# A change to a kernel

A Trainium2 kernel in raw Bass. Each change is traced through the code before it is run; then its result is given, and at the end why.

## The inputs

From the reference program:

~~~python
D_MODEL = 1024
BATCH = 1
SEQ = 1024
DEPTH = 2
DEC_BATCH = 1
DEC_SEQ = 32
PAST_LEN = 512
CHUNK = 64
QBLOCK = 128
N_A = DEPTH // 2
N_B = DEPTH - N_A
H_A = 8
DK_A = D_MODEL // (2 * H_A)
DV_A = D_MODEL // H_A
QK_A = H_A * DK_A
V_A = H_A * DV_A
IN_A = 2 * QK_A + 2 * V_A + 2 * H_A
H_B = 8
HD_B = D_MODEL // (2 * H_B)
K_B = H_B * 2 * HD_B
V_B = H_B * 2 * HD_B
Q_B = H_B * 2 * HD_B
D_FF = 4 * D_MODEL
EPS = 1e-6
NEG_INF = -1e30
kernel_name = 'yoco_mlstm_diffattn_stream_step'
_drawn_inputs = setup_inputs
def setup_inputs(seed: int = 0) -> dict:
    key = jax.random.key(seed)
    ks = jax.random.split(key, 32)
    def nrm(k, shape, scale):
        return jax.random.normal(k, shape, jnp.float32) * scale
    return {
        'x_prompt': nrm(ks[0], (BATCH, SEQ, D_MODEL), 1.0),
        'x_sample': nrm(ks[1], (DEC_BATCH, DEC_SEQ, D_MODEL), 1.0),
        'cache_k': nrm(ks[2], (DEC_BATCH, PAST_LEN, H_B, 2, HD_B), 1.0),
        'cache_v': nrm(ks[3], (DEC_BATCH, PAST_LEN, H_B, 2 * HD_B), 1.0),
        'state_c': nrm(ks[4], (N_A, DEC_BATCH, H_A, DK_A, DV_A), 0.5),
        'state_n': nrm(ks[5], (N_A, DEC_BATCH, H_A, DK_A), 0.5),
        'state_m': nrm(ks[6], (N_A, DEC_BATCH, H_A), 1.0),
        'w_in_a': nrm(ks[7], (N_A, D_MODEL, IN_A), D_MODEL ** -0.5),
        'b_i_a': nrm(ks[8], (N_A, H_A), 0.1),
        'b_f_a': 3.0 + nrm(ks[9], (N_A, H_A), 0.5),
        'g_h_a': 1.0 + nrm(ks[10], (N_A, V_A), 0.02),
        'w_out_a': nrm(ks[11], (N_A, V_A, D_MODEL), V_A ** -0.5),
        'g_kv': 1.0 + nrm(ks[12], (D_MODEL,), 0.02),
        'w_kv': nrm(ks[13], (D_MODEL, K_B + V_B), D_MODEL ** -0.5),
        'w_q_b': nrm(ks[14], (N_B, D_MODEL, Q_B), D_MODEL ** -0.5),
        'lambda_q1': nrm(ks[15], (N_B, HD_B), 0.1),
        'lambda_k1': nrm(ks[16], (N_B, HD_B), 0.1),
        'lambda_q2': nrm(ks[17], (N_B, HD_B), 0.1),
        'lambda_k2': nrm(ks[18], (N_B, HD_B), 0.1),
        'g_sub_b': 1.0 + nrm(ks[19], (N_B, V_B), 0.02),
        'w_o_b': nrm(ks[20], (N_B, V_B, D_MODEL), V_B ** -0.5),
        'g_mix_pre': 1.0 + nrm(ks[21], (DEPTH, D_MODEL), 0.02),
        'g_mix_post': 1.0 + nrm(ks[22], (DEPTH, D_MODEL), 0.02),
        'g_ffn_pre': 1.0 + nrm(ks[23], (DEPTH, D_MODEL), 0.02),
        'g_ffn_post': 1.0 + nrm(ks[24], (DEPTH, D_MODEL), 0.02),
        'w_up': nrm(ks[25], (DEPTH, D_MODEL, D_FF), D_MODEL ** -0.5),
        'w_down': nrm(ks[26], (DEPTH, D_FF, D_MODEL), D_FF ** -0.5),
    }
def setup_inputs(seed=0):
    import zlib
    import numpy as np
    out = dict(_drawn_inputs(seed))
    spreads = {}
    factors = {'g_h_a': 3.607,
     'g_kv': 2.857,
     'lambda_k2': 3.9,
     'g_sub_b': 5.544,
     'g_mix_post': 2.903,
     'g_ffn_pre': 3.21,
     'g_ffn_post': 3.373}
    for name, (base, spread) in spreads.items():
        noise = np.random.default_rng([zlib.crc32(name.encode()), seed]).standard_normal(out[name].shape)
        drawn = base * np.exp(spread * noise) if base else spread * noise
        out[name] = __import__('jax').numpy.asarray(drawn.astype(out[name].dtype))
    for name, factor in factors.items():
        out[name] = (out[name] * factor).astype(out[name].dtype)
    return out
~~~

## The kernel

This version passes the check below. Parts that the changes do not touch are left out, as marked.

~~~python
from contextlib import ExitStack
import math
import concourse.bass as bass
from concourse import mybir
F32 = mybir.dt.float32
F32R = mybir.dt.float32r
ALU = mybir.AluOpType
ACT = mybir.ActivationFunctionType
AX = mybir.AxisListType.X
P = 128
D = 1024
KB = D // P
SEQ, DEC = 1024, 32
T = SEQ + DEC
NG = 3
G = T // NG
# ... lines 17 to 20 left out
NT = SEQ // P
NCH = NT + 1
# ... lines 23 to 27 left out
LAM_INIT = 0.8 - 0.6 * math.exp(-0.3)
# ... lines 29 to 47 left out
GAINS = ["mix_pre0", "mix_pre1", "mix_post0", "mix_post1", "ffn_pre0", "ffn_pre1", "ffn_post0", "ffn_post1",
         "kv", "h", "sub"]
R_U, R_INTER, R_G, R_EM, R_LI, R_LF, R_M, R_FC = range(8)
def stream_step(nc, x_prompt, x_sample, cache_k, cache_v, state_c, state_n, state_m, w_in, b_i, b_f, g_h, w_out,
# ... lines 52 to 54 left out
    with ExitStack() as ctx:
        def sb(name, shape, dt=F32, scope=ctx):
            return scope.enter_context(nc.sbuf_tensor(name, shape, dt))
        sems = {}
        def sem(name):
            if name not in sems:
                sems[name] = ctx.enter_context(nc.semaphore(name))
            return sems[name]
        X = sb("X", [P, KB, T])
        XH = sb("XH", [P, KB, T], F32R)
        XL = sb("XL", [P, KB, T], F32R)
        WR = sb("WR", [P, 2, D])
        WH = sb("WH", [P, 2, D], F32R)
        WL = sb("WL", [P, 2, D], F32R)
        RB = sb("RB", [P, T])
        STG = sb("STG", [P, 2, T])
        SQ = sb("SQ", [P, T])
        TV = sb("TV", [P, 3, NCH])
        ident = sb("ident", [P, P])
        ones = sb("ones", [P, 1])
        GN = sb("GN", [P, len(GAINS) * KB])
        lam = sb("lam", [P, 8])
# ... lines 77 to 80 left out
        with ExitStack() as sc:
            KK = sb("KK", [P, 2, NKEY], F32, sc)
            VV = sb("VV", [P, 2, 13, P], F32, sc)
            QQ = sb("QQ", [P, 2, T], F32, sc)
            CK = sb("CK", [P, 4, P], F32, sc)
            with ExitStack() as under:
                OT = sb("OT", [P, 2, NCH, P], F32, under)
            P0 = sb("P0", [P, 3, D], F32, sc)
            P1 = sb("P1", [P, 2, D], F32, sc)
            TT = sb("TT", [P, 2, KB, P], F32, sc)
            OC = sb("OC", [P, 2, NCH, P], F32, sc)
            SQS = sb("SQS", [P, NCH, P], F32, sc)
            AS = sb("AS", [P, 6, 4], F32, sc)
            SM = sb("SM", [P, 2, 2, NCH], F32, sc)
            HS = sb("HS", [P, 4, NCH], F32, sc)
            MA = sb("MA", [P, P], F32, sc)
            MB = sb("MB", [P, P], F32, sc)
# ... lines 98 to 104 stand in the diff
            HH = sb("HH", [P, 4, T], F32R, sc)
            HL = sb("HL", [P, 4, T], F32R, sc)
            with ExitStack() as under:
                OUTA = sb("OUTA", [P, 3, D], F32, under)
            with ExitStack() as under:
                STG2 = sb("STG2", [P, 2, T], F32, under)
            MT = sb("MT", [P, 2, G], F32, sc)
            M2 = sb("M2", [P, 2, G], F32, sc)
        with ExitStack() as sc:
            WG = sb("WG", [P, KB, 16], F32, sc)
            WGH = sb("WGH", [P, KB, 40], F32R, sc)
            WGL = sb("WGL", [P, KB, 40], F32R, sc)
# ... lines 117 to 123 stand in the diff
            KN = sb("KN", [P, 4 * P], F32, sc)
            VC = sb("VC", [P, H, DV + 1], F32, sc)
            DT = sb("DT", [P, H, LC], F32, sc)
            SD = sb("SD", [P, H, LC], F32, sc)
            QI = sb("QI", [P, NPAIR, LC], F32, sc)
            CB = sb("CB", [P, NPAIR, DV + 1], F32, sc)
# ... lines 130 to 134 left out
        SN = SQ[:, 0:H * DV].rearrange("p (h e) -> p h e", h=H)
        with ExitStack() as sc:
            OG = sb("OG", [P, 4, T], F32, sc)
        PS = ctx.enter_context(nc.psum_tensor("PS", [P, 8, 512], F32))
        def gcol(name, k):
            j = GAINS.index(name) * KB
            return GN[:, j + k:j + k + 1] if isinstance(k, int) else GN[:, bass.ds(k + j, 1)]
        def grp(g):
            return slice(g * G, (g + 1) * G)
# ... lines 144 to 159 left out
        def y_half(t, b):
            row = OUTA[:, t, :] if t < 3 else WR[:, t - 3, :] if t < 5 else OUTB[0:P if t < NT else DEC, t - 5, :]
            return row[:, 512 * b:512 * b + 512]
        block = ctx.enter_context(nc.Block())
        w_in2, w_out2 = w_in[0], w_out[0]
        def weight_cols(w, c):
            return w[:, bass.ds(c * P, P)].rearrange("(k p) n -> p k n", p=P)
        def barrier(e, n):
# ... lines 168 to 174 stand in the diff
                self.sample = isinstance(i, int) and self.n == NT
                self.L = DEC if self.sample else LC
                self.f = slice(0, self.L)
                self.cols = slice(SEQ, T) if self.sample else bass.ds(self.n * LC, LC)
                self.state = CS if self.sample else CB
# ... lines 180 to 221 left out
                return P0[self.f, self.third, 0:self.keys]
            def second_map(self):
                return P1[self.f, self.par, 0:self.keys]
        FILL = (2, 3, 4, 5, 6, 7)
        TAKE = (4, 6, 8)
# ... lines 227 to 233 stand in the diff
                 "b3": ("y0", "y1", "y2")}
        STATS["b2"] = STATS["b0"]
        UNITS_AT = {"b0": 3, "b1": 4, "b2": 3}
        def stat(name, what):
            return 6 * BOUNDS[name] + STATS[name].index(what)
        def pieces(g):
            return [(3 * g + p, g * G + p * P, min(P, G - p * P)) for p in range(3)]
        class Items:
            def __init__(self, name):
                self.b, self.mlp = BOUNDS[name], name in MLP_BOUND
                if self.mlp:
                    self.order = [(o, g) for g in range(NG) for o in range(KB)]
                else:
                    self.order = [(o, g) for o in range(4) for g in range(NG)]
# ... lines 248 to 252 left out
            def whole(self, g):
                return self.adds(self.order.index((KB - 1, g)))
            def reuse(self, i):
                o, g = self.order[i]
                return self.adds(self.order.index((o - 2, g))) if o > 2 else None
# ... lines 258 to 262 left out
                return [j for j in js if j >= 0]
            def rest(self):
                return range(self.steps(23)[-1] + 1, 24)
            def at(self, n):
                return self.first + (n if self.mlp else n // 2)
# ... lines 268 to 294 stand in the diff
            def load_cols(w, u0, n, i0=0):
                with sp.Fori(i0, n // 2) as i:
                    for s in range(2):
                        load(2 * i + (u0 + s), s, weight_cols(w, 2 * i + s))
            def load_mlp(l, u0):
                up = w_up[l]
                down = w_down[l]
                with sp.Fori(0, FFG) as j:
                    for m in range(4):
                        load(8 * j + (u0 + m), m % 2, weight_cols(up, 4 * j + m))
                    for d in range(4):
                        src = down[bass.ds(j * 512, 512), 256 * d:256 * d + 256].rearrange("(k p) n -> p k n", p=P)
                        load(8 * j + (u0 + 4 + d), d % 2, src, 4)
# ... lines 308 to 311 left out
            def chunk_loads(C, N, N2):
                sp.wait_ge(sem("c_kw"), C.n + 1)
                sp.dma_start(DT[:, :, N.f], gate_s[0][:, N.cols].unsqueeze(0).to_broadcast([P, H, N.L]))\
                    .then_inc(sem("dt_in"), 16)
                sp.wait_ge(sem("c_num"), C.n + 1)
                for a in range(2):
                    sp.dma_start(QI[64 * a:64 * a + 64, :, N.f],
                                 gate_s[1].rearrange("(p a) t -> a p t", a=2)[a][:, N.cols].unsqueeze(0)
                                 .to_broadcast([64, NPAIR, N.L])).then_inc(sem("qi_in"), 16)
                if N2 is not None:
                    sp.wait_ge(sem("c_scores"), C.n + 1)
                    sp.dma_start(CH[:, N2.par, :, N2.f], proj_s[0:16, :, N2.cols].rearrange("b p t -> p b t"))\
                        .then_inc(sem(f"ch_in{N2.par}"), 16)
                    sp.wait_ge(sem("c_turned"), N.n + 1)
                    sp.dma_start(RC[:, :, N2.f], rows[0:H, 2:4, N2.cols]).then_inc(sem("rc_in"), 16)
# ... lines 327 to 338 left out
            for t in range(NCH):
                sp.wait_ge(sem("y_out_a"), t + 1 + min(t + 1, 5))
                if t >= 5:
                    sp.wait_ge(sem("y_out_d"), t - 4)
                for b in range(2):
                    dst = y_t[t] if t < NT else y_sample[0]
                    sp.dma_start(dst[:, 512 * b:512 * b + 512], y_half(t, b)).then_inc(sem("y_st"), 16)
            sp.wait_ge(sem("y_st"), 32 * NCH)
        @block.tensor
        def _(pe):
            mm_done, bank_free, w_lo = sem("mm_done"), sem("bank_free"), sem("w_lo")
            def three(out, lh, ll, rh, rl, start, stop):
                pe.matmul(out, lh, rh, start=start, stop=False)
                pe.matmul(out, lh, rl, start=False, stop=False)
                return pe.matmul(out, ll, rh, start=False, stop=stop)
            def unit(s, w_count, g0, behind=None):
                pe.wait_ge(w_lo, w_count)
                for g in range(NG):
                    bank = PS[:, 3 * s + g, 0:G]
                    pe.wait_ge(bank_free, g0 + (g + 1))
                    for k in range(KB):
                        ws = slice(k * P, k * P + P)
                        mm = three(bank, WH[:, s, ws], WL[:, s, ws], XH[:, k, grp(g)], XL[:, k, grp(g)],
                                   k == 0, k == KB - 1)
                    mm.then_inc(mm_done, 1)
                    if behind is not None:
                        behind(g)
# ... lines 366 to 369 left out
            def first_pair(u0, g0, split, n=2, behind=None):
                pe.wait_ge(w_lo, u0 + n)
                pe.wait_ge(bank_free, g0 + 3 * n)
                for k in range(KB):
                    pe.wait_ge(sem("x_lo"), KB * SPLITS[split] + k + 1)
                    ws = slice(k * P, k * P + P)
                    for s in range(n):
                        for g in range(NG):
                            mm = three(PS[:, 3 * s + g, 0:G], WH[:, s, ws], WL[:, s, ws], XH[:, k, grp(g)],
                                       XL[:, k, grp(g)], k == 0, k == KB - 1)
                            if k == KB - 1:
                                mm.then_inc(mm_done, 1)
# ... lines 382 to 412 left out
            def spread_first():
                pe.wait_ge(sem("n0_pow"), 1)
                for t in range(NCH):
                    L = P if t < NT else DEC
                    if t == NT:
                        pe.wait_ge(sem("rb"), 1)
                    mm = pe.matmul(PS[:, 6 + t // 4 % 2, (t % 4) * P:(t % 4) * P + L],
                                   TV[0:L, 2, t:t + 1].to_broadcast([L, P]), ident[0:L, 0:L], start=True, stop=True)
# ... lines 421 to 453 stand in the diff
            unit(0, FILL0, 3 * (FILL0 - 1))
            def turn_in(C):
                pe.wait_ge(sem(f"ch_in{C.par}"), 16 * C.half + 16)
                pe.wait_ge(sem("rc_in"), 16 * C.n + 16)
                pe.wait_ge(sem("c_hn"), 4 * C.n + 4)
                pe.wait_ge(sem("c_qn"), 4 * C.n + 4)
                pe.wait_ge(sem("c_y"), C.n + 1)
                for b in range(4):
                    pe.transpose(PS[C.f, 6, b * P:b * P + P], CH[:, C.par, 4 + b, C.f], ident[:, :])
                for b in range(H):
                    pe.transpose(PS[C.f, b // 4, (b % 4) * P:(b % 4) * P + P], CH[:, C.par, 8 + b, C.f], ident[:, :])
                pe.transpose(PS[C.f, 2, 496:496 + H], RC[:, 0, C.f], ident[0:H, 0:H])
                pe.transpose(PS[C.f, 2, 496 + H:512], RC[:, 1, C.f], ident[0:H, 0:H]).then_inc(sem("c_turned"), 1)
# ... lines 467 to 510 left out
            def fill(C, g):
                s = (C.par + 1) % 2
                pe.wait_ge(w_lo, C.n + (FILL0 + 1))
                pe.wait_ge(bank_free, 3 * C.n + (RING + 3 * FILL0 + g))
                for k in range(KB):
                    ws = slice(k * P, k * P + P)
                    mm = three(PS[:, 7, 0:G], WH[:, s, ws], WL[:, s, ws], XH[:, k, grp(g)], XL[:, k, grp(g)],
                               k == 0, k == KB - 1)
                mm.then_inc(mm_done, 1)
# ... lines 520 to 531 left out
            pe.sem_inc(sem("c_hT"), 1)
# ... lines 533 to 544 left out
            def out_last(name, u0, g0):
                for u in (2, 3):
                    unit(u % 2, u0 + u + 1, g0 + 3 * u)
                for g in range(NG):
                    for u in range(4, KB):
                        t = 4 * g + u - 4
                        if g == 0:
                            pe.wait_ge(w_lo, u0 + u + 1)
                        pe.wait_ge(bank_free, g0 + 12 + t + 1)
# ... lines 554 to 561 left out
                        mm.then_inc(mm_done, 1)
# ... lines 563 to 565 left out
            def boundary(name, u0, g0):
                b, nu = BOUNDS[name], UNITS_AT[name]
                for g in range(NG):
                    for s in range(nu):
                        if g == 0:
                            pe.wait_ge(w_lo, u0 + s + 1)
                        pe.wait_ge(bank_free, g0 + nu * g + s + 1)
                        for k in range(KB):
                            if s == 0:
                                pe.wait_ge(sem("bx_lo"), 24 * b + 8 * g + k + 1)
                            ws = slice(k * P, k * P + P)
# ... lines 577 to 592 left out
                        mm.then_inc(mm_done, 1)
# ... lines 594 to 602 left out
            def mlp(l, u0, g0):
                def group(j, first=False):
                    for m in range(4 if first else 0, 4):
                        unit(m % 2, 8 * j + (u0 + m + 1), 36 * j + (g0 + 3 * m))
                    for d in range(4):
                        s = d % 2
                        pe.wait_ge(w_lo, 8 * j + (u0 + 5 + d))
                        for b in range(2):
                            for g in range(NG):
                                pe.wait_ge(bank_free, 36 * j + (g0 + 12 + 6 * d + 3 * b + g + 1))
                                for k in range(4):
# ... lines 614 to 616 left out
                                    ws = slice(k * 256 + b * P, k * 256 + b * P + P)
# ... lines 618 to 626 left out
                for g in range(NG):
                    for d in range(4):
                        for b in range(2):
# ... lines 630 to 633 left out
                            for k in range(4):
                                if d == 0 and b == 0:
                                    pe.wait_ge(sem("h_lo"), 12 * j + (96 * l + 3 * k + g + 1))
                                if d < 2:
                                    ws = slice(k * 256 + b * P, k * 256 + b * P + P)
# ... lines 639 to 668 left out
            for k in range(KB):
                ws = slice(k * P, k * P + P)
# ... lines 671 to 718 left out
            def att_values(t, first):
# ... lines 720 to 724 left out
                if t.sample:
                    pe.sem_inc(sem("sample_step"), 1)
# ... lines 727 to 730 left out
            def att_out(h, hp, r, taken):
# ... lines 732 to 734 left out
                if r == 2:
                    pe.sem_inc(sem("sample_step"), 1)
# ... lines 737 to 741 left out
            def att_fill(q, t):
# ... lines 743 to 746 left out
                if i0 == 0:
                    pe.wait_ge(sem("kc_in"), t.h + 1)
                    pe.wait_ge(w_lo, 2 * q + (U_Q + t.hp + 2))
                if i0 % 24 == 0:
                    pe.wait_ge(bank_free, 6 * q + (RING + unit0 + g))
                for k in range((i0 % 24) // 3, (i0 % 24) // 3 + 4):
                    ws = slice(k * P, k * P + P)
                    mm = three(PS[:, 7, 0:G], WH[:, s, ws], WL[:, s, ws], XH[:, k, grp(g)], XL[:, k, grp(g)],
                               k == 0, k == KB - 1)
                if i0 % 24 == 12:
                    mm.then_inc(mm_done, 1)
# ... lines 758 to 763 left out
            def att_turn_of_loop(q, first=False, last=False):
                for m in range(TPT + (3 if last else 0)):
# ... lines 766 to 776 left out
                    if not (first and m < 3):
                        o = Tile(q, m - 3)
                        if m < TPT and t.i in OUT_ROUND and not (first and t.hp == 0):
                            pe.wait_ge(sem("a_otc"), 3 * t.h + (OUT_ROUND.index(t.i) - 2))
# ... lines 781 to 793 left out
            def out_rows(t):
                L = P if t < NT else DEC
                pe.wait_ge(sem("x_new"), 72 + 8 * (-(-(t * P + L) // G)))
# ... lines 797 to 814 left out
        def _(act):
            mm_done, bank_free, w_hi = sem("mm_done"), sem("bank_free"), sem("w_hi")
            def split_hi(s, u2, g):
                act.wait_ge(sem(f"w_in{s}"), 16 * u2 + 16)
                if g is not None:
                    act.wait_ge(mm_done, g)
                act.activation(WH[:, s, :], WR[:, s, :], ACT.Copy).then_inc(w_hi, 1)
            def split_spare(e, u2, g, mlp):
                act.wait_ge(sem(f"w_in{e % 2}"), 16 * u2 + 16)
                act.wait_ge(mm_done, g)
                act.activation(spare(e, mlp)[0], raw_in(e % 2), ACT.Copy).then_inc(w_hi, 1)
            def take_first():
                for b, c in enumerate((slice(0, 512), slice(512, SEQ), slice(SEQ, T))):
                    act.wait_ge(sem("n0_spread"), b + 1)
                    act.activation(RB[:, c], PS[:, 6 + b % 2, 0:c.stop - c.start], ACT.Copy).then_inc(sem("rb"), 1)
            def take_rms(name, what):
                act.wait_ge(sem("tok_spread"), stat(name, what) + 1)
                act.activation(RB[:, grp(int(what[1]))], PS[:, 6, 0:G], ACT.Copy).then_inc(sem("rb"), 1)
            def square(it, i, freed):
# ... lines 834 to 837 left out
                else:
                    act.wait_ge(mm_done, freed - RING + i + 1)
                if it.reuse(i) is not None:
                    act.wait_ge(sem("yq_add"), it.reuse(i))
                act.activation(SQ[:, grp(g)] if o == 0 else STG[:, o % 2, grp(g)], Y[:, o, grp(g)] if it.mlp else ps,
                               ACT.Square).then_inc(sem("squared"), 1)
                if not it.mlp:
                    act.activation(Y[:, o, grp(g)], ps, ACT.Copy).then_inc(bank_free, 1)
            def x_step(name, j, pre):
                b, g, k = BOUNDS[name], j // KB, j % KB
                act.wait_ge(sem("x_new"), 24 * b + j + 1)
                act.activation(XH[:, k, grp(g)], X[:, k, grp(g)], ACT.Copy, scale=gcol(pre, k)).then_inc(sem("bx_hi"), 1)
# ... lines 850 to 853 left out
            def last_pass(name, pre, freed, u0, done):
# ... lines 855 to 866 left out
                for j in it.rest() if pre else ():
                    if j == (8 if it.mlp else 15):
                        split_spare(0 if it.mlp else 2, u0 // 2 + 1, 0, False)
                    if j == 10 and it.mlp:
                        split_spare(1, u0 // 2 + 1, 0, False)
                    for n, what in ((10, "y2"), (13, "x0"), (20, "x1")) if it.mlp else ((16, "y2"), (21, "x1")):
# ... lines 873 to 911 stand in the diff
            def stored_unit(i, s, n3, dst):
                act.wait_ge(bank_free, n3 + (RING + 3))
                store(s, dst, STG[:, s, :])
                split_hi(s, i + 1, n3 + 3)
            split_hi(1, 0, None)
# ... lines 917 to 919 left out
            act.activation(tmp, tmp, ACT.Exp, scale=-1.0).then_inc(sem("g_exp"), 1)
# ... lines 921 to 924 left out
            act.activation(tmp, m_, ACT.Exp, scale=-1.0).then_inc(sem("g_fin"), 1)
# ... lines 926 to 929 left out
            act.dma_start(m_prompt[0].rearrange("b h -> h b"), rows[0:H, R_M, SEQ - 1:SEQ]).then_inc(sem("m_st"), 16)
            act.dma_start(m_sample[0].rearrange("b h -> h b"), rows[0:H, R_M, T - 1:T]).then_inc(sem("m_st"), 16)
# ... lines 932 to 948 left out
            def load_inter(C):
                for a in range(2):
                    act.dma_start(QI[64 * a:64 * a + 64, :, C.f],
                                  gate_s[1].rearrange("(p a) t -> a p t", a=2)[a][:, C.cols].unsqueeze(0)
                                  .to_broadcast([64, NPAIR, C.L])).then_inc(sem("qi_in"), 16)
# ... lines 954 to 964 left out
            def chunk_in(C):
                act.wait_ge(sem("c_turned"), C.n + 1)
                act.activation(KN[C.f, :], PS[C.f, 6, :], ACT.Copy, scale=K_SCALE).then_inc(sem("c_kn"), 1)
# ... lines 968 to 974 left out
            def chunk_out(C):
                act.wait_ge(sem("c_num"), C.n + 1)
                act.wait_ge(sem("c_hT"), C.n + 1)
                for a in range(2):
                    act.activation(HN[C.f, a:6:2, :], PS[C.f, a, 0:3 * (DV + 1)].rearrange("p (h e) -> p h e", h=3)[:, :, 0:DV],
                                   ACT.Copy).then_inc(sem("c_hn"), 1)
                for a in range(2):
                    act.activation(HN[C.f, 6 + a, :], PS[C.f, 2 + 3 * a, 0:DV], ACT.Copy).then_inc(sem("c_hn"), 1)
# ... lines 983 to 985 left out
                for a in range(2):
                    act.activation(C.number(2)[:, 6 + a:7 + a], PS[C.f, 2 + 3 * a, DV:DV + 1], ACT.Copy).then_inc(sem("c_qn"), 1)
                act.wait_ge(sem("c_hn"), 4 * C.n + 8)
                act.activation(SN[C.f, :, :], HN[C.f, :, :], ACT.Square).then_inc(sem("c_sn"), 1)
# ... lines 990 to 994 left out
            act.sem_inc(sem("c_hn"), 4)
            act.sem_inc(sem("c_qn"), 4)
# ... lines 997 to 1026 left out
            for k in range(KB):
# ... lines 1028 to 1030 left out
                act.activation(XH[:, k, :], Y[:, k, :], ACT.Copy).then_inc(sem("x_hi"), 1)
# ... lines 1032 to 1049 left out
            def mlp(l, u0, g0):
                def half(j, n, m, g):
                    act.wait_ge(bank_free, RING + 36 * j + (g0 + n + 1))
                    act.activation(HH[:, m, grp(g)], MT[:, n % 2, :], ACT.Square).then_inc(sem("h_hi"), 1)
# ... lines 1054 to 1169 left out
                            .then_inc(sem("x_hi"), 1)
# ... lines 1171 to 1174 left out
                            act.wait_ge(sem("x_lo"), KB * SPLITS["wo"] + k - 1)
# ... lines 1176 to 1180 left out
            def att_exp(t, m, first):
# ... lines 1182 to 1186 left out
                act.activation(t.first_map() if m == 0 else t.second_map(), t.score(m), ACT.Exp, bias=t.number(m),
                               accum_out=t.total(m)).then_inc(sem("a_exp"), 1)
            def att_out(h, r, dst):
                act.wait_ge(sem("a_oT"), 3 * h + (r + 1))
                c = slice(512 * r, min(512 * r + 512, T))
                act.activation(dst[:, c], PS[:, 6, 0:c.stop - c.start], ACT.Copy).then_inc(sem("a_otc"), 1)
# ... lines 1193 to 1222 left out
            act.activation(XH[:, KB - 2, :], OTS, ACT.Copy, scale=gcol("sub", KB - 2)).then_inc(sem("x_hi"), 1)
            att_square(H - 1, 1)
            act.wait_ge(sem("x_lo"), KB * SPLITS["wo"] + KB - 2)
# ... lines 1226 to 1228 left out
            act.activation(XH[:, KB - 1, :], OTL, ACT.Copy, scale=gcol("sub", KB - 1)).then_inc(sem("x_hi"), 1)
# ... lines 1230 to 1242 left out
        def _(dve):
            mm_done, bank_free, w_hi, w_lo = sem("mm_done"), sem("bank_free"), sem("w_hi"), sem("w_lo")
            def split_lo(s, u1):
                dve.wait_ge(w_hi, u1)
                dve.tensor_tensor(WL[:, s, :], WR[:, s, :], WH[:, s, :].bitcast(F32), ALU.subtract).then_inc(w_lo, 1)
            def split_spare(e, u1, mlp):
                dve.wait_ge(w_hi, u1)
                hi, lo = spare(e, mlp)
                dve.tensor_tensor(lo, raw_in(e % 2), hi.bitcast(F32), ALU.subtract).then_inc(w_lo, 1)
# ... lines 1252 to 1259 left out
            def step_lo(name, j, pre):
                g, k = j // KB, j % KB
                dve.wait_ge(sem("bx_hi"), 24 * BOUNDS[name] + j + 1)
                dve.scalar_tensor_tensor(XL[:, k, grp(g)], X[:, k, grp(g)], gcol(pre, k), XH[:, k, grp(g)].bitcast(F32),
                                         ALU.mult, ALU.subtract).then_inc(sem("bx_lo"), 1)
            def x_step(name, j, post, pre):
# ... lines 1266 to 1268 left out
                for b in range(0 if k == 0 else k + 1, min(k + 2, KB)):
                    dve.tensor_tensor(Y[:, b, grp(g)], Y[:, b, grp(g)], RB[:, grp(g)], ALU.mult).then_inc(sem("y_scaled"), 1)
# ... lines 1271 to 1289 left out
            def first_take(n):
# ... lines 1291 to 1293 left out
                dve.wait_ge(mm_done, G_KV + n + 1)
                dve.tensor_tensor(kv_stage(s)[:, grp(g)], PS[:, n % 6, 0:G], RB[:, grp(g)], ALU.mult).then_inc(bank_free, 1)
            def last_pass(name, post, pre, done, u0):
# ... lines 1297 to 1299 left out
                for i in range(it.first, 24):
                    o, g = it.order[i]
                    if it.mlp:
                        dve.wait_ge(mm_done, done + i + 1)
                        y = Y[:, o, grp(g)]
                        dve.tensor_tensor(y, y, PS[:, i % 6, 0:G], ALU.add).then_inc(bank_free, 1)
# ... lines 1306 to 1335 left out
            def x_lo(k, gain, name):
                dve.wait_ge(sem("x_hi"), KB * SPLITS[name] + k + 1)
                if gain is None:
                    dve.tensor_tensor(XL[:, k, :], Y[:, k, :], XH[:, k, :].bitcast(F32), ALU.subtract)\
                        .then_inc(sem("x_lo"), 1)
                    return
                src = X[:, k, :] if name != "wo" else STG[:, k % 2, :] if k < KB - 2 else OTS if k < KB - 1 else OTL
                dve.scalar_tensor_tensor(XL[:, k, :], src, gcol(gain, k), XH[:, k, :].bitcast(F32),
                                         ALU.mult, ALU.subtract).then_inc(sem("x_lo"), 1)
            dve.memset(TV[:, :, :], 1.0)
            dve.memset(half[:, :], -0.5)
            dve.memset(mean_eps[:, 0:1], 1.0 / P)
# ... lines 1348 to 1357 stand in the diff
                dve.wait_ge(sem("wg_hi"), 2)
# ... lines 1359 to 1388 stand in the diff
                ins.then_inc(sem("lam"), 1)
                dve.wait_ge(sem("lam"), link[0])
            dve.wait_ge(sem("consts"), 16 * 7)
            ln(dve.tensor_tensor(lam_in[:, 0, :], lam_in[:, 0, :], lam_in[:, 1, :], ALU.mult))
            ln(dve.tensor_tensor(lam_in[:, 2, :], lam_in[:, 2, :], lam_in[:, 3, :], ALU.mult))
            ln(dve.reduce_sum(lam[:, 0:1], lam_in[:, 0, :], AX))
            ln(dve.reduce_sum(lam[:, 1:2], lam_in[:, 2, :], AX))
            dve.wait_ge(sem("rst"), 1)
            dve.wait_ge(sem("rb"), 3)
            for g in range(NG):
                dve.wait_ge(sem("gates_mm"), g + 1)
                dve.tensor_tensor(rows[0:H, R_LI, grp(g)], PS[0:H, 5 - g, 0:G], RB[0:H, grp(g)], ALU.mult)\
# ... lines 1401 to 1403 left out
            def take(s, g, n):
                dve.wait_ge(mm_done, n)
# ... lines 1406 to 1451 left out
            dve.sem_inc(sem("c_y"), 2)
# ... lines 1453 to 1461 left out
            def inter(C):
# ... lines 1463 to 1466 left out
                dve.tensor_tensor(QI[:, :, C.f], CH[:, C.par, 0:4, C.f], QI[:, :, C.f], ALU.mult).then_inc(sem("c_qi"), 1)
# ... lines 1468 to 1473 left out
            def weighted(C):
                dve.wait_ge(sem("c_scores"), C.n + 1)
                dve.wait_ge(sem("c_dt"), 8 * C.n + 8)
                for a in range(2):
                    dve.scalar_tensor_tensor(SD[C.f, a:H:2, C.f], PS[C.f, 3 + a, 0:4 * C.L].rearrange("p (h t) -> p h t", h=4),
                                             K_SCALE, DT[C.f, a:H:2, C.f], ALU.mult, ALU.mult).then_inc(sem("c_sd"), 1)
# ... lines 1480 to 1504 left out
            def normed(C):
                dve.wait_ge(sem("c_pow"), C.n + 1)
                cl(C, 8, dve.tensor_tensor(C.number(7), C.number(6), C.number(3), ALU.mult))
                dve.tensor_tensor(HN[C.f, :, :], HN[C.f, :, :], C.number(7).unsqueeze(2).to_broadcast([C.L, H, DV]),
                                  ALU.mult).then_inc(sem("c_hs"), 1)
# ... lines 1510 to 1513 left out
            def take_o(C, g):
# ... lines 1515 to 1517 left out
                dve.wait_ge(mm_done, 3 * C.n + (3 * FILL0 + g + 1))
                dve.tensor_tensor(STG[:, s, grp(g)], PS[:, 7, 0:G], RB[:, grp(g)], ALU.mult).then_inc(bank_free, 1)
# ... lines 1520 to 1718 left out
            dve.wait_ge(sem("x_lo"), KB * SPLITS["wo"] + KB)
# ... lines 1720 to 1731 left out
            pool.memset(ident[:, :], 0.0).then_inc(sem("ident"), 1)
            pool.wait_ge(sem("ident"), 1)
            pool.affine_select(out=ident[:, :], in_=ident[:, :], compare_op=ALU.not_equal, fill=1.0, base=0,
                               pattern=[[-1, P]], channel_multiplier=1).then_inc(sem("ident"), 1)
# ... lines 1736 to 1823 left out
~~~

## The check

Each version is built for the chip and then run in the instruction-level simulator with its race detector on. The run must end, and the outputs must be finite and agree with the reference within bounds. A version can fail by a data race, a semaphore race, a deadlock, NaN or inf, wrong values, a read of memory that it has not written, or a refusal by the build. The simulator fills memory that was never written with NaN and refuses most reads of bytes that still belong to an earlier tile. The race detector takes semaphore waits and drains, with what follows from them, as order. Queue order serves between TensorE's matmuls and transposes, except in the row-tile case below; on another engine it does not order a compute instruction's write after an earlier compute instruction's read, whatever the distance. It also counts as data races, when nothing orders them, two engines on one PSUM bank and 32-partition quadrant, reads included; two matmuls from different row tiles of one tiling mode into one bank and quadrant; and two Pool instructions in which different Q7 cores both read or both write the same 16 partitions, the cores being counted from each operand's start partition. A wait on an engine's compute instruction covers its earlier compute instructions. Most reads of SBUF or PSUM bytes last written under another tensor's name are refused, padding included.

## Change 1, to the kernel above

~~~diff
--- before.py
+++ after.py
@@ -98,7 +98,7 @@
         OTS, OTL = SQ[:, :], STG[:, 0, :]
         Y = sb("Y", [P, KB, T])
         rows = Y
-        XG = Y[:, :, :].rearrange("p k t -> p (k t)")[:, 0:2 * D].rearrange("p (j b t) -> p j b t", j=2, b=KB)
+        XT = Y[:, :, :].rearrange("p k t -> p (k t)")[:, 0:NT * D].rearrange("p (j n) -> p j n", j=NT)
         with ExitStack() as sc:
             with ExitStack() as under:
                 OUTB = sb("OUTB", [P, 4, D], F32, under)
@@ -117,7 +117,7 @@
             RST = sb("RST", [H, T], F32, sc)
             gain_rows = sb("gain_rows", [len(GAINS) * KB, P], F32, sc)
             lam_in = sb("lam_in", [P, 4, DK], F32, sc)
-            XT = sb("XT", [P, 4, D], F32, sc)
+            XS = sb("XS", [DEC, D], F32, sc)
         with ExitStack() as sc:
             CH = sb("CH", [P, 2, 16, LC], F32, sc)
             RC = sb("RC", [H, 2, LC], F32, sc)
@@ -168,7 +168,6 @@
             e.drain().then_inc(sem("phase"), 1)
             e.wait_ge(sem("phase"), 4 * n)
         PHASES = ["load"]
-        WEIGHTS_AT = 5
         class Chunk:
             def __init__(self, i, m):
                 self.n, self.par, self.half = 2 * i + m, m % 2, i + m // 2
@@ -227,7 +226,7 @@
         OUT_ROUND = (6, 7, 8)
         ATT_SET = 8
         PH = {n: i + 1 for i, n in enumerate(PHASES)}
-        SPLITS = {n: i for i, n in enumerate(["h", "n2", "wo"])}
+        SPLITS = {n: i for i, n in enumerate(["n0", "h", "n2", "wo"])}
         BOUNDS = {n: i for i, n in enumerate(["b0", "b1", "b2", "b3"])}
         MLP_BOUND = ("b1", "b3")
         STATS = {"b0": ("y0", "y1", "x0", "y2", "x1", "x2"), "b1": ("y0", "y1", "y2", "x0", "x1", "x2"),
@@ -268,27 +267,22 @@
         @block.sync
         def _(sp):
             gains_in, consts = sem("gains_in"), sem("consts")
+            x_t = x_prompt[0].rearrange("(t p) n -> t p n", p=P)
+            for t in range(NT):
+                sp.dma_start(XT[:, t, :], x_t[t]).then_inc(sem(f"x_in{t}"), 16)
+            sp.dma_start(XS[:, :], x_sample[0]).then_inc(sem(f"x_in{NT}"), 16)
+            sp.dma_start(WR[:, 0, :].rearrange("p (k n) -> p k n", k=KB), weight_cols(w_in2, 0)).then_inc(sem("w_in0"), 16)
+            sp.dma_start(WG[:, :, :], w_in2[:, 3072:3088].rearrange("(k p) n -> p k n", p=P)).then_inc(sem("wg_in"), 16)
             for j, (w, r) in enumerate([(g_mix_pre, 0), (g_mix_post, 16), (g_ffn_pre, 32), (g_ffn_post, 48)]):
                 sp.dma_start(gain_rows[r:r + 16, :], w.rearrange("l (k p) -> (l k) p", p=P)).then_inc(gains_in, 16)
             sp.dma_start(gain_rows[64:72, :], g_kv.rearrange("(k p) -> k p", p=P)).then_inc(gains_in, 16)
             sp.dma_start(gain_rows[72:80, :], g_h.rearrange("l (k p) -> (l k) p", p=P)).then_inc(gains_in, 16)
             sp.dma_start(gain_rows[80:88, :], g_sub.rearrange("l (k p) -> (l k) p", p=P)).then_inc(gains_in, 16)
-            x_t = x_prompt[0].rearrange("(t p) n -> t p n", p=P)
-            for j in range(4):
-                sp.dma_start(XT[:, j, :], x_t[j]).then_inc(sem(f"x_in{j}"), 16)
-            for s in range(2):
-                sp.dma_start(WR[:, s, :].rearrange("p (k n) -> p k n", k=KB),
-                             weight_cols(w_in2, s)).then_inc(sem(f"w_in{s}"), 16)
-            sp.dma_start(WG[:, :, :], w_in2[:, 3072:3088].rearrange("(k p) n -> p k n", p=P)).then_inc(sem("wg_in"), 16)
+            sp.dma_start(WR[:, 1, :].rearrange("p (k n) -> p k n", k=KB), weight_cols(w_in2, 1)).then_inc(sem("w_in1"), 16)
             for j, v in enumerate([b_i, b_f, state_m[0]]):
                 sp.dma_start(bg[:, j:j + 1], v.rearrange("l h -> h l")).then_inc(consts, 16)
             for j, v in enumerate([lq1, lk1, lq2, lk2]):
                 sp.dma_start(lam_in[:, j, :], v.to_broadcast([P, DK])).then_inc(consts, 16)
-            for t in range(4, NCH):
-                sp.wait_ge(sem("x_turned"), t - 3)
-                sp.wait_ge(sem("x_sumsq"), t - 3)
-                sp.dma_start(XT[:, t % 4, :] if t < NT else XT[0:DEC, 0, :], x_t[t] if t < NT else x_sample[0])\
-                    .then_inc(sem(f"x_in{t % 4}"), 16)
             def load(w, s, src, k=KB):
                 sp.wait_ge(sem("w_lo"), w - 1)
                 sp.dma_start(WR[:, s, :].rearrange("p (k n) -> p k n", k=k), src).then_inc(sem(f"w_in{s}"), 16)
@@ -421,33 +415,38 @@
                     if t % 4 == 3 or t == NT:
                         mm.then_inc(sem("n0_spread"), 1)
             barrier(pe, PH["load"])
+            pe.wait_ge(sem("ident"), 2)
+            for t in range(NCH):
+                L = P if t < NT else DEC
+                src = XT[:, t, :] if t < NT else XS[:, :]
+                pe.wait_ge(sem(f"x_in{t}"), 16)
+                if t >= 4:
+                    pe.wait_ge(sem("x_cp"), t - 3)
+                for b in range(KB):
+                    mm = pe.transpose(PS[:, 2 * (t % 4) + b // 4, (b % 4) * L:(b % 4 + 1) * L], src[:, b * P:b * P + P],
+                                      ident[0:L, 0:L])
+                mm.then_inc(sem("x_turned"), 1)
             pe.wait_ge(sem("gains_in"), 16 * 7)
-            pe.wait_ge(sem("ident"), 2)
-            pe.transpose(PS[:, 7, 0:88], gain_rows[:, :], ident[0:88, 0:88]).then_inc(sem("gains_turned"), 1)
-            with pe.Fori(0, NT // 4) as i:
-                for j in range(4):
-                    pe.wait_ge(sem(f"x_in{j}"), 16 * i + 16)
-                    pe.wait_ge(sem("x_cp_a"), 4 * i + (j + 1))
-                    pe.wait_ge(sem("x_cp_d"), 4 * i + (j + 1))
-                    for b in range(KB):
-                        mm = pe.transpose(PS[:, 2 * (j % 2) + b // 4, (b % 4) * P:(b % 4) * P + P],
-                                          XT[:, j, b * P:b * P + P], ident[:, :])
-                    mm.then_inc(sem("x_turned"), 1)
-            pe.wait_ge(sem("x_in0"), 16 * (NT // 4 + 1))
-            pe.wait_ge(sem("x_cp_a"), NT + 1)
-            pe.wait_ge(sem("x_cp_d"), NT + 1)
-            for b in range(KB):
-                mm = pe.transpose(PS[:, b // 4, (b % 4) * DEC:(b % 4 + 1) * DEC], XT[0:DEC, 0, b * P:b * P + P], ident[0:DEC, 0:DEC])
-            mm.then_inc(sem("x_turned"), 1)
+            pe.transpose(PS[:, 0, 256:344], gain_rows[:, :], ident[0:88, 0:88]).then_inc(sem("gains_turned"), 1)
             pe.wait_ge(sem("wg_lo"), 1)
-            for g in range(NG):
-                pe.wait_ge(sem("x_lo0"), -(-(g + 1) * G // P))
-                for k in range(KB):
+            pe.wait_ge(w_lo, 1)
+            pe.wait_ge(sem("x_cp"), NCH)
+            pe.wait_ge(sem("gains"), 1)
+            for k in range(KB):
+                pe.wait_ge(sem("x_lo"), KB * SPLITS["n0"] + k + 1)
+                ws = slice(k * P, k * P + P)
+                for g in range(NG):
                     mm = three(PS[0:40, 5 - g, 0:G], WGH[:, k, :], WGL[:, k, :], XH[:, k, grp(g)], XL[:, k, grp(g)],
                                k == 0, k == KB - 1)
-                mm.then_inc(sem("gates_mm"), 1)
-            spread_first()
-            unit(0, 1, 0)
+                    if k == KB - 1:
+                        mm.then_inc(sem("gates_mm"), 1)
+                for g in range(NG):
+                    mm = three(PS[:, g, 0:G], WH[:, 0, ws], WL[:, 0, ws], XH[:, k, grp(g)], XL[:, k, grp(g)],
+                               k == 0, k == KB - 1)
+                    if k == KB - 1:
+                        mm.then_inc(mm_done, 1)
+                if k == 4:
+                    spread_first()
             pe.wait_ge(sem("gates_read"), 6)
             unit(1, 2, 3)
             dense(U_PROJ, G_PROJ, 16)
@@ -873,39 +872,28 @@
                         if j == n:
                             take_rms(name, what)
                     x_step(name, j, pre)
-            act.sem_inc(sem("x_cp_a"), 2)
             barrier(act, PH["load"])
-            act.wait_ge(sem("gains_turned"), 1)
-            act.activation(GN[:, :], PS[:, 7, 0:88], ACT.Copy).then_inc(sem("gains"), 1)
+            act.activation(lam[:, 6:7], ones[:, :], ACT.Square)
             def weights_hi():
                 split_hi(0, 0, None)
                 act.wait_ge(sem("wg_in"), 16)
                 act.wait_ge(sem("wg_zero"), 2)
                 act.activation(WGH[:, :, 0:8], WG[:, :, 0:8], ACT.Copy).then_inc(sem("wg_hi"), 1)
                 act.activation(WGH[:, :, 32:40], WG[:, :, 8:16], ACT.Copy).then_inc(sem("wg_hi"), 1)
-            def tile(t):
-                return (slice(t * P, t * P + P), P) if t < NT else (slice(SEQ, T), DEC)
-            def x_tile(t):
-                c, L = tile(t)
-                act.wait_ge(sem(f"x_in{t % 4}"), 16 * (t // 4) + 16)
+            for t in range(NCH):
+                L = P if t < NT else DEC
+                act.wait_ge(sem(f"x_in{t}"), 16)
                 if t:
                     act.wait_ge(sem("x_sumsq"), t)
-                act.activation(SQ[0:L, 0:D], XT[0:L, t % 4, :], ACT.Square, accum_out=TV[0:L, 0, t:t + 1])\
-                    .then_inc(sem("x_sumsq"), 1)
-                act.wait_ge(sem("x_turned"), t + 1)
-                act.activation(X[:, 0:4, c], PS[:, 2 * (t % 2), 0:4 * L].rearrange("p (b t) -> p b t", b=4), ACT.Copy)\
-                    .then_inc(sem("x_cp_a"), 1)
-            def x_hi(t):
-                c, L = tile(t)
-                act.wait_ge(sem("x_scaled"), t + 1)
-                act.activation(XH[:, :, c], XG[:, t % 2, :, 0:L], ACT.Copy).then_inc(sem("x_hi0"), 1)
-            for t in range(NCH + 1):
-                if t < NCH:
-                    x_tile(t)
-                if t >= 1:
-                    x_hi(t - 1)
-                if t == WEIGHTS_AT:
-                    weights_hi()
+                act.activation(SQ[0:L, 0:D], XT[:, t, :] if t < NT else XS[:, :], ACT.Square,
+                               accum_out=TV[0:L, 0, t:t + 1]).then_inc(sem("x_sumsq"), 1)
+            weights_hi()
+            act.wait_ge(sem("gains_turned"), 1)
+            act.activation(GN[:, :], PS[:, 0, 256:344], ACT.Copy).then_inc(sem("gains"), 1)
+            act.wait_ge(sem("gains"), 1)
+            act.wait_ge(sem("x_cp"), NCH)
+            for k in range(KB):
+                act.activation(XH[:, k, :], X[:, k, :], ACT.Copy, scale=gcol("mix_pre0", k)).then_inc(sem("x_hi"), 1)
             take_first()
             def store(s, dst, src, name="stg"):
                 act.dma_start(dst, src).then_inc(sem(f"{name}{s}"), 16)
@@ -1348,10 +1336,7 @@
             dve.memset(mean_eps[:, 1:2], EPS)
             dve.memset(ones[:, :], 1.0 / D)
             dve.sem_inc(bank_free, RING)
-            dve.sem_inc(sem("x_cp_d"), 2)
             barrier(dve, PH["load"])
-            dve.wait_ge(sem("gains"), 1)
-            dve.tensor_scalar(GN[:, 80:88], GN[:, 80:88], 1.0 - LAM_INIT, None, ALU.mult)
             def weights_lo():
                 split_lo(0, 1)
                 dve.wait_ge(sem("wg_zero"), 2)
@@ -1359,30 +1344,21 @@
                 dve.tensor_tensor(WGL[:, :, 0:8], WG[:, :, 0:8], WGH[:, :, 0:8].bitcast(F32), ALU.subtract)
                 dve.tensor_tensor(WGL[:, :, 32:40], WG[:, :, 8:16], WGH[:, :, 32:40].bitcast(F32), ALU.subtract)\
                     .then_inc(sem("wg_lo"), 1)
-            def x_tile(t):
+            for t in range(NCH):
                 c, L = (slice(t * P, t * P + P), P) if t < NT else (slice(SEQ, T), DEC)
+                b = 2 * (t % 4)
                 dve.wait_ge(sem("x_turned"), t + 1)
-                dve.tensor_copy(X[:, 4:8, c], PS[:, 2 * (t % 2) + 1, 0:4 * L].rearrange("p (b t) -> p b t", b=4))\
-                    .then_inc(sem("x_cp_d"), 1)
-                dve.wait_ge(sem("x_cp_d"), t + 3)
-                dve.wait_ge(sem("x_cp_a"), t + 3)
-                g0 = GAINS.index("mix_pre0") * KB
-                dve.tensor_tensor(XG[:, t % 2, :, 0:L], X[:, :, c], GN[:, g0:g0 + KB].unsqueeze(2).to_broadcast([P, KB, L]),
-                                  ALU.mult).then_inc(sem("x_scaled"), 1)
-            def x_lo0(t):
-                c, L = (slice(t * P, t * P + P), P) if t < NT else (slice(SEQ, T), DEC)
-                dve.wait_ge(sem("x_hi0"), t + 1)
-                dve.tensor_tensor(XL[:, :, c], XG[:, t % 2, :, 0:L], XH[:, :, c].bitcast(F32), ALU.subtract)\
-                    .then_inc(sem("x_lo0"), 1)
-            for t in range(NCH + 1):
-                if t < NCH:
-                    x_tile(t)
-                if t >= 1:
-                    x_lo0(t - 1)
-                if t == WEIGHTS_AT:
-                    weights_lo()
+                dve.tensor_copy(X[:, :, c].rearrange("p (a b) t -> p a b t", a=2),
+                                PS[:, b:b + 2, 0:4 * L].rearrange("p a (b t) -> p a b t", b=4)).then_inc(sem("x_cp"), 1)
+            weights_lo()
+            dve.wait_ge(sem("x_cp"), NCH)
+            dve.wait_ge(sem("gains"), 1)
+            x_lo(0, "mix_pre0", "n0")
             dve.wait_ge(sem("x_sumsq"), NCH)
             dve.tensor_scalar(TV[:, 1, :], TV[:, 0, :], 1.0 / D, EPS, ALU.mult, ALU.add).then_inc(sem("n0_var"), 1)
+            for k in range(1, KB):
+                x_lo(k, "mix_pre0", "n0")
+            dve.tensor_scalar(GN[:, 80:88], GN[:, 80:88], 1.0 - LAM_INIT, None, ALU.mult)
             link = [0]
             def ln(ins):
                 link[0] += 1
~~~

### Trace

1. Hunks in order.
   - XG view of Y becomes XT, a [P, 8, 1024] view of Y. The old XT tile goes, and XS [32, 1024] arrives.
   - WEIGHTS_AT goes. SPLITS gains "n0" at index 0, moving h, n2 and wo to 1, 2 and 3.
   - SP: nine x loads on x_in0..x_in8, WR slot 0, WG, gain rows, WR slot 1, then consts. The ring reload loop goes.
   - PE: nine tiles transposed over all eight banks, gated by x_cp. The gains transpose moves from bank 7 to PS[:, 0, 256:344]. The gates and unit 0 are fused over k, with spread_first at k == 4.
   - ACT: a warm-up Square into lam[:, 6:7], nine Squares, weights_hi, the GN copy from bank 0, and eight XH casts on x_hi.
   - DVE: one two-bank copy per tile on x_cp, weights_lo, x_lo calls on x_lo, n0_var, and the GN 80:88 scaling moved later.

2. Space and views. Y holds 8*1056 = 8448 floats per partition, and XT takes 8192 of them, so the view is in bounds. XS costs 4096 bytes where the old XT cost 16384, so the scope shrinks. Each XT column block is written by its own DMA under the tensor Y and read under Y. XS rows 0:32 are written whole by x_in8, and src[:, b*P:b*P+P] reads 32 rows with ident[0:32, 0:32]. Those reads are of written bytes.

3. Does `rows = Y` overwrite XT early? The DVE write `rows[0:H, R_LI, grp(g)]` waits `gates_mm`, which PE reaches after all its transposes. DVE has also waited `x_sumsq` >= NCH, so the ACT reads of XT are done. Printed writers of rows are therefore ordered; any Pool writer is in left-out lines.

4. Semaphores on loads. x_in{t} gets 16 once and is waited at 16 once by PE and once by ACT. gains_in gets 4+3 increments of 16 = 112, matching `16 * 7`. w_in0 and w_in1 get one each, as before. The removed waits on x_cp_a, x_cp_d, x_hi0, x_lo0 and x_scaled go with their increments; both sem_inc lines leave too.

5. Tile loop by hand.
   - t=0: PE writes banks 0 and 1, x_turned = 1. DVE waits 1 and copies PS[:, 0:2, 0:512], x_cp = 1.
   - t=3: banks 6 and 7, no wait needed since they are fresh.
   - t=4: PE waits x_cp >= 1, then writes banks 0 and 1. Tile 0's copy is complete, so this is ordered.
   - t=7: waits x_cp >= 4, banks 6 and 7.
   - t=8: waits x_cp >= 5, meaning tile 4's copy. L = 32, so it writes bank 0 columns 0:128 and bank 1 columns 0:128, then x_turned = 9.
   DVE's ninth trip waits x_turned >= 9 and reads PS[:, 0:2, 0:128], giving x_cp = 9. The source view [P, 2, 4, L] matches the destination X view [P, 2, 4, L], and only one input comes from PSUM.

6. What follows tile 8 on PE? The lines are `pe.wait_ge(sem("gains_in"), 16 * 7)` and `pe.transpose(PS[:, 0, 256:344], gain_rows[:, :], ...)`. This writes bank 0 on all 128 partitions. The question is whether DVE's ninth copy, which reads bank 0, is finished. PE's last wait on x_cp was 5. gains_in is raised by SP's DMAs only, and those DMAs wait on nothing from DVE. `pe.wait_ge(sem("x_cp"), NCH)` stands after the transpose, beyond the wg_lo and w_lo waits. So no chain leads from DVE's ninth copy to the gains transpose.
   In the other direction, DVE waits x_turned >= 9, which is raised before the gains transpose, so nothing makes the copy wait for it either.
   Columns 0:128 and 256:344 are disjoint, yet the Trainium skill's PSUM page says a different address in the same bank and quadrant still collides and that guarding has to be by bank. All four quadrants are shared. This is an unordered pair.

7. ACT has the same exposure. `act.wait_ge(sem("gains_turned"), 1)` precedes the read of PS[:, 0, 256:344]. At that point ACT has waited, since the barrier, x_in, x_sumsq, w_in0, wg_in, wg_zero and gains_turned, none of which follows DVE's ninth copy. Its x_cp wait stands after the read. ACT and DVE reading one bank and quadrant unordered is a second pair, since reads against reads count.

8. Fused k loop. PE waits wg_lo, w_lo 1, x_cp 9 and gains 1 before writing banks 5, 4, 3 and 0, 1, 2, so DVE's tile copies and ACT's GN read are past. Each bank has one accumulation group open, started at k == 0. Spread writes banks 6 and 7, disjoint from the six open ones. mm_done reaches 3, the count that unit 0 gave before.

9. Does the loop hang? k=0 needs x_lo 1: DVE's x_lo(0) needs x_hi 1, from ACT after gains and x_cp 9. weights_lo needs w_hi 1 and wg_hi 2, which ACT raises in weights_hi before it waits gains_turned. spread_first at k=4 needs n0_pow, which should follow n0_var (the Pool lines are left out); n0_var comes after x_lo(0) and x_sumsq 9. At t=8 spread waits rb 1, which take_first gives after the eight casts and n0_spread 1. The casts do not wait for PE's loop, so it moves on. k=7 needs x_lo 8, from DVE without any PE wait. There is no cycle.

10. GN and numbering. DVE waits gains before x_lo reads GN, and scales columns 80:88 while ACT reads columns 0:8, which are disjoint. ACT waits on its own gains increment before using GN as a scale. Printed later waits on x_hi and x_lo use KB * SPLITS[...], so eight more increments shift both sides alike. The warm-up writes lam column 6 from ones, which was set before the barrier; printed lam uses are columns 0 and 1.

11. Weighing. The data path comes out numerically right and nothing blocks. The bank 0 overlap in step 6, PE writing while DVE's tile 8 read is unordered, is met first, at the end of the tile loop; step 7's ACT read against the same copy is next. It does not depend on timing when order is taken from semaphores. The forecast is a data race reported on PSUM bank 0.

Verdict before the run: it fails with a data race (chance of passing: 6 in 100).

### Result

The version failed with a data race.

~~~text
PsumBankConflict: PSUM bank conflict (core 0): PE WRITE(PS) and the earlier DVE READ(PS) both use PSUM bank 0, partitions 0-31, and nothing orders them: the earlier instruction is DVE instruction #14 and engine PE is only synchronized with DVE instructions through #10.
Prior Instruction I-13380 : DVE TensorCopy wait:S[x_turned]>=9 out=[dt.float32@X_set+1024:[[8448, 128], [1056, 8], [1, 32]]] in=[dt.float32@PS_set:[[4096, 128], [512, 2], [1, 128]]]  update:S[x_cp]++1
Current Instruction I-580 :  PE Matmult wait:S[gains_in]>=112 out=[dt.float32@PS_set+256:[[4096, 128], [1, 88]]] in=[dt.float32@ident_set:[[128, 88], [1, 88]], dt.float32@gain_rows_set:[[128, 88], [1, 128]]] start_tensor_calc=True stop_tensor_calc=True is_transpose=True tile_size=(128, 128) tile_position=(0, 0)  update:S[gains_turned]++1
~~~

## Trying a fix

Step 6 found this pair: PE's gains transpose I-580 against DVE's `x_turned` >= 9 copy, DVE instruction #14, on bank 0. PE is synchronized only through #10, tile 4's copy, `x_cp` >= 5. Moving `x_cp` >= `NCH` ahead of the transpose also orders step 7's ACT read.

~~~diff
--- before.py
+++ after.py
@@ -428,8 +428,8 @@
                 mm.then_inc(sem("x_turned"), 1)
             pe.wait_ge(sem("gains_in"), 16 * 7)
+            pe.wait_ge(sem("x_cp"), NCH)
             pe.transpose(PS[:, 0, 256:344], gain_rows[:, :], ident[0:88, 0:88]).then_inc(sem("gains_turned"), 1)
             pe.wait_ge(sem("wg_lo"), 1)
             pe.wait_ge(w_lo, 1)
-            pe.wait_ge(sem("x_cp"), NCH)
             pe.wait_ge(sem("gains"), 1)
             for k in range(KB):
~~~

All nine DVE copies now precede the transpose, and `gains_turned` carries that order to ACT's bank 0 read. The ninth copy needs only `x_turned` >= 9, raised before the moved wait, so no cycle appears. Counts and space stay as they were. The remaining risk is a second fault that the first one hid, such as a left-out Pool writer of `rows` or a left-out wait on `x_lo` or `x_hi`; the printed lines show none. Chance of passing: 85 in 100.

The patched version passed the check.

The pass confirms that the moved wait orders PE's transpose after the ninth copy; on a chip the patched version was not run. It cures the fault with no more order than bank 0 needs, and gives up the overlap of that copy with the gains transpose. Bank 7, as before the change, would also serve after `x_cp` >= 8, with ACT's read moved. Step 7's read was not tested alone.

## Why change 1 failed

The deciding rule is the Trainium skill's, on its PSUM page: two engines must be kept apart by bank and quadrant, not by address. In the kernel before change 1 the gains went to bank 7, while tiles used banks 0 to 3.

On a chip an overlap in time raises `PSUM_COLLISION` and mostly corrupts the colliding read, by that page; this version on a chip is not run.

The trace in hindsight. The forecast was right, by the reported cause. Step 6 decided it, and its count of the last wait holds.

Step 7's second pair, ACT's read of bank 0 against the same copy, is real in the printed code but not in the message. In the patched version ACT still reads bank 0, now ordered after the ninth copy through PE's wait and `gains_turned`.

The open points on deadlock, on `rows` over `XT` and on the fused loop are settled for the simulator by the pass of the patched version, which keeps them. Steps 3 and 9 leaned on left-out Pool lines, which each of them said.

To carry over. When a tile ring is widened over PSUM banks that also hold a one-off result, check which copy the last wait covers, and compare the result's bank and quadrants, not its columns, with those of every tile copy still unwaited, the short last tile included.
